# A change to a kernel

A Trainium2 kernel in raw Bass. Each change is traced through the code before it is run; then its result is given, and at the end why.

## The inputs

From the reference program:

~~~python
D_MODEL = 1024
BATCH = 1
SEQ = 256
DEPTH = 2
N_A_LAYERS = DEPTH // 2
N_B_LAYERS = DEPTH - N_A_LAYERS
DIFF_HEADS = 8
DIFF_SUB_DIM = D_MODEL // (2 * DIFF_HEADS)
DIFF_V_DIM = 2 * DIFF_SUB_DIM
SWA_Q_HEADS = 16
SWA_KV_HEADS = 2
SWA_HEAD_DIM = D_MODEL // SWA_Q_HEADS
SWA_GROUP = SWA_Q_HEADS // SWA_KV_HEADS
SWA_KV_WIDTH = SWA_KV_HEADS * SWA_HEAD_DIM
WINDOW = 128
BLOCK = 128
D_FF = 2816
ROPE_THETA = 500000.0
ROT_DIM = SWA_HEAD_DIM // 4
NORM_EPS = 1e-5
kernel_name = "yoco_diffattn_swa_sink_macaron"
_drawn_inputs = setup_inputs
def setup_inputs(seed: int = 0) -> dict:
    key = jax.random.key(seed)
    ks = iter(jax.random.split(key, 40))
    f32 = jnp.float32
    def dense(shape, fan_in):
        return jax.random.normal(next(ks), shape, f32) * (fan_in ** -0.5)
    def gain(shape):
        return 1.0 + 0.02 * jax.random.normal(next(ks), shape, f32)
    def small(shape, s):
        return s * jax.random.normal(next(ks), shape, f32)
    x = jax.random.normal(next(ks), (BATCH, SEQ, D_MODEL), f32)
    offsets = jax.random.randint(next(ks), (BATCH, 1), 0, 4096, dtype=jnp.int32)
    positions = jnp.arange(SEQ, dtype=jnp.int32)[None, :] + offsets
    return {
        "x": x,
        "positions": positions,
        "ln_ffn1": gain((DEPTH, D_MODEL)),
        "ffn1_w_gate": dense((DEPTH, D_MODEL, D_FF), D_MODEL),
        "ffn1_w_up": dense((DEPTH, D_MODEL, D_FF), D_MODEL),
        "ffn1_w_down": dense((DEPTH, D_FF, D_MODEL), D_FF),
        "ln_mix": gain((DEPTH, D_MODEL)),
        "ln_ffn2": gain((DEPTH, D_MODEL)),
        "ffn2_w_gate": dense((DEPTH, D_MODEL, D_FF), D_MODEL),
        "ffn2_w_up": dense((DEPTH, D_MODEL, D_FF), D_MODEL),
        "ffn2_w_down": dense((DEPTH, D_FF, D_MODEL), D_FF),
        "a_w_qkv": dense((N_A_LAYERS, D_MODEL, 3 * D_MODEL), D_MODEL),
        "a_w_o": dense((N_A_LAYERS, D_MODEL, D_MODEL), D_MODEL),
        "a_lambda_q1": small((N_A_LAYERS, DIFF_SUB_DIM), 0.1),
        "a_lambda_k1": small((N_A_LAYERS, DIFF_SUB_DIM), 0.1),
        "a_lambda_q2": small((N_A_LAYERS, DIFF_SUB_DIM), 0.1),
        "a_lambda_k2": small((N_A_LAYERS, DIFF_SUB_DIM), 0.1),
        "a_subln": gain((N_A_LAYERS, DIFF_V_DIM)),
        "b_w_q": dense((N_B_LAYERS, D_MODEL, D_MODEL), D_MODEL),
        "b_b_q": small((N_B_LAYERS, D_MODEL), 0.02),
        "b_sinks": small((N_B_LAYERS, SWA_Q_HEADS), 0.5),
        "b_w_o": dense((N_B_LAYERS, D_MODEL, D_MODEL), D_MODEL),
        "b_b_o": small((N_B_LAYERS, D_MODEL), 0.02),
        "kv_norm": gain((D_MODEL,)),
        "kv_w_k": dense((D_MODEL, SWA_KV_WIDTH), D_MODEL),
        "kv_b_k": small((SWA_KV_WIDTH,), 0.02),
        "kv_w_v": dense((D_MODEL, SWA_KV_WIDTH), D_MODEL),
        "kv_b_v": small((SWA_KV_WIDTH,), 0.02),
        "final_norm": gain((D_MODEL,)),
    }
def setup_inputs(seed=0):
    import zlib
    import numpy as np
    out = dict(_drawn_inputs(seed))
    spreads = {}
    factors = {'ln_ffn1': 4.238,
     'ln_ffn2': 6.343,
     'a_subln': 4.293,
     'b_b_q': 8.0,
     'b_sinks': 28.689,
     'b_b_o': 31.84,
     'kv_norm': 8.0,
     'kv_b_k': 59.708,
     'kv_b_v': 35.688,
     'final_norm': 7.506}
    for name, (base, spread) in spreads.items():
        noise = np.random.default_rng([zlib.crc32(name.encode()), seed]).standard_normal(out[name].shape)
        drawn = base * np.exp(spread * noise) if base else spread * noise
        out[name] = __import__('jax').numpy.asarray(drawn.astype(out[name].dtype))
    for name, factor in factors.items():
        out[name] = (out[name] * factor).astype(out[name].dtype)
    return out
~~~

## The kernel

This version passes the check below. Parts that the changes do not touch are left out, as marked.

~~~python
import math
from contextlib import ExitStack
import numpy as np
import concourse.bass as bass
from concourse import mybir
F32 = mybir.dt.float32
F32R = mybir.dt.float32r
BF16 = mybir.dt.bfloat16
I32 = mybir.dt.int32
ALU = mybir.AluOpType
ACT = mybir.ActivationFunctionType
AX = mybir.AxisListType
P = 128
D = 1024
SEQ = 256
FF = 2816
KT = D // P
NPOS = SEQ // P
BANK = 512
UNIT = 2048
UNITS_HELD = 4
CH = 256
N_CHUNK = FF // CH
# ... lines 24 to 27 left out
H_BLOCKS = N_CHUNK // 2
H_READS = 4
HEADS = 8
HD = 64
ROT = 16
KVW = 128
# ... lines 34 to 36 left out
SCALE = HD ** -0.5
MASKED = -3.0e38
U_FFN1_0 = 0
U_QKV = U_FFN1_0 + FFN_UNITS
U_WO_A = U_QKV + 12
U_FFN2_0 = U_WO_A + 4
U_KV = U_FFN2_0 + FFN_UNITS
U_FFN1_1 = U_KV + 1
U_WQ = U_FFN1_1 + FFN_UNITS
# ... lines 46 to 52 stand in the diff
    def __init__(self):
        self.n = {}
        self.turn = None
        self.per_turn = {}
    def next(self, key):
        self.n[key] = self.n.get(key, 0) + 1
        return self.last(key)
    def last(self, key):
        n = self.n.get(key, 0)
        if self.turn is not None and key in self.per_turn:
# ... lines 63 to 65 left out
        self.turn, self.per_turn, self.before = turn, per_turn, dict(self.n)
    def leave(self, turns):
        for key in set(self.n) | set(self.per_turn):
# ... lines 69 to 71 left out
        self.turn = None
def split_2pi():
    rest, parts = 2 * math.pi, []
    for _ in range(3):
        e = math.floor(math.log2(rest)) - 11
        part = math.floor(rest / 2.0 ** e) * 2.0 ** e
# ... lines 78 to 80 left out
def trunk(nc, a, out):
    with ExitStack() as ctx:
        def sb(name, shape, dt=F32):
            return ctx.enter_context(nc.sbuf_tensor(name, shape, dt))
        def sem(name):
            return ctx.enter_context(nc.semaphore(name))
        raw = sb("raw", [P, UNITS_HELD, UNIT])
        w_hi = sb("w_hi", [P, UNITS_HELD, UNIT], F32R)
        w_lo = sb("w_lo", [P, UNITS_HELD, UNIT], F32R)
        xT_hi = sb("xT_hi", [P, KT, SEQ], F32R)
        xT_lo = sb("xT_lo", [P, KT, SEQ], F32R)
# ... lines 92 to 98 left out
        xn = sb("xn", [P, NPOS, D])
        junk = sb("junk", [P, D], BF16)
        vec = sb("vec", [P, VEC_RING, D])
        silu = sb("silu", [P, NPOS, 2, CH])
        h = sb("h", [P, NPOS, 2 * CH])
        shared = sb("shared", [P, 1536])
# ... lines 105 to 121 left out
        ident = sb("ident", [P, P])
# ... lines 123 to 128 left out
        rstd = sb("rstd", [P, NPOS])
# ... lines 130 to 141 left out
        kT_b = shared[:, 1024:1536].rearrange("p (g s) -> p g s", g=2)
        a_mix = shared[:, 0:1024].rearrange("p (r n) -> p r n", r=2)
        lams = vec[:, 2, 0:4 * HD].rearrange("p (i d) -> p i d", i=4)
        lamp = vec[:, 2, 4 * HD:6 * HD].rearrange("p (i d) -> p i d", i=2)
# ... lines 146 to 151 stand in the diff
        qT = att_2[:, 2 * D:4 * D].rearrange("p (k s) -> p k s", k=HEADS)
        kT_a = [f[:, 4 * D:5 * D].rearrange("p (k s) -> p k s", k=HEADS // 2) for f in (att_1, att_2)]
        pT = att_1[:, 0:2 * D].rearrange("p (r n) -> p r n", r=2)
        kv_xn = [h[:, :, :].rearrange("p a n -> p (a n)"), att_1[:, 2 * KT * SEQ:2 * KT * SEQ + D]]
        probs = [silu[:, :, :, :].rearrange("p a b n -> p (a b n)"),
                 h[:, :, :].rearrange("p a n -> p (a n)")]
        bank = [ctx.enter_context(nc.psum_tensor(f"bank{b}", [P, BANK], F32)) for b in range(8)]
        s_x = [sem(f"s_x{i}") for i in range(NPOS)]
# ... lines 160 to 167 stand in the diff
        s_used = sem("s_used")
        s_filled = sem("s_filled")
        s_read = [sem(f"s_read{b}") for b in range(8)]
# ... lines 171 to 179 left out
        s_turned = [sem(f"s_turned{i}") for i in range(NPOS)]
        s_bounced = [sem(f"s_bounced{i}") for i in range(NPOS)]
        s_hT = [sem(f"s_hT{i}") for i in range(NPOS)]
        s_hT_lo = [sem(f"s_hT_lo{i}") for i in range(NPOS)]
        s_hipart = sem("s_hipart")
        s_ss = sem("s_ss")
        s_rstd = sem("s_rstd")
# ... lines 187 to 201 left out
        def acc(pos, j):
            return 2 * pos + j
        def slot(u):
            return u % UNITS_HELD
        def own(pos):
            return slice(P * pos, P * (pos + 1))
# ... lines 208 to 215 left out
        ROUNDS = rounds(0) + rounds(1)
        NORMS = ["ln_ffn1_0", "ln_mix_0", "ln_ffn2_0", "kv_norm", "ln_ffn1_1", "ln_mix_1", "ln_ffn2_1",
                 "final_norm"]
        def xn_count(name, pos):
            if name in ("kv_norm", "ln_ffn1_1"):
                return NPOS * NORMS.index("kv_norm") + 2 * pos + (1 if name == "kv_norm" else 2)
            return NPOS * NORMS.index(name) + pos + 1
        def rstd_count(name, pos):
            at = NORMS.index("kv_norm" if name == "ln_ffn1_1" else name)
            return NPOS * (at - (at > NORMS.index("ln_ffn1_1"))) + pos + 1
        def xn_of(name, pos):
            return kv_xn[pos] if name == "kv_norm" else xn[:, pos, :]
        def x_banks(name, pos):
            if name in ("kv_norm", "ln_ffn1_1"):
                return (4, 5) if name == "kv_norm" else (6, 7)
            return 4 + 2 * pos, 5 + 2 * pos
# ... lines 232 to 241 left out
            return ROTATED[what] + half_no(pos, j)
        def qk_bank(which, pos, j):
# ... lines 244 to 249 stand in the diff
            n = VECS.index(name)
            return n % VEC_RING, 16 * (n // VEC_RING + 1)
        filled = {}
        FILLED_PER_TURN = 2
        taken = {}
        def in_sbuf(eng, key):
            b, n = taken[key]
# ... lines 257 to 264 stand in the diff
            count = [0]
            def take(b, turn=None):
                if turn is not None:
                    pe.wait_ge(s_read[b], turn + uses[b])
                elif uses[b]:
                    pe.wait_ge(s_read[b], uses[b])
                uses[b] += 1
            def fill(mm, key):
                mm.then_inc(s_filled, 1)
                count[0] += 1
                filled[key] = count[0]
            def note(key, b):
# ... lines 277 to 294 stand in the diff
                    fill(mm, key)
                if half == 1:
                    note((*key, pos), b)
# ... lines 298 to 333 left out
            def transposes(srcs, b, key, turn=None):
                take(b, turn)
                for i, src in enumerate(srcs):
                    mm = nc.tensor.transpose(bank[b][:, P * i:P * (i + 1)], src, ident[:, :])
                fill(mm, key)
                note(key, b)
            def tiles(view, j):
                return [view[:, BANK * j + P * i:BANK * j + P * (i + 1)] for i in range(4)]
            def x_transposes(name, pos):
                pe.wait_ge(s_xn, xn_count(name, pos))
                for j, b in enumerate(x_banks(name, pos)):
                    transposes(tiles(xn_of(name, pos), j), b, ("xT", name, pos, j))
            def x_ready(name, pos):
                for j in range(2):
                    in_sbuf(pe, ("xT", name, pos, j))
            def h_transposes(pos, f):
                b = acc(pos, 0)
                pe.wait_ge(s_read[b], uses[b])
                transposes([h[:, pos, P * i:P * (i + 1)] for i in range(2)], 4 + 2 * pos, ("hT", f, pos))
            def ffn(f, u0, name, next_name):
# ... lines 354 to 359 stand in the diff
                        if name == "ln_ffn1_1":
                            x_transposes("kv_norm", 1)
                        x_transposes(name, 1)
                    columns_pass(u0 + 4 * g + 3, 1, 0, 1, ("gu", f, g, 1), turn)
                    if g == 0:
                        if name == "ln_ffn1_1":
                            kv_pass(1)
                        x_ready(name, 1)
# ... lines 368 to 376 stand in the diff
                assert count[0] - at[0] == FILLED_PER_TURN
                count[0] += FILLED_PER_TURN * (LOOP_TURNS - 1)
                for b in range(8):
                    uses[b] += (uses[b] - at[1][b]) * (LOOP_TURNS - 1)
                turn_of(4)
                gate_up(20, 1, 0, 5)
# ... lines 383 to 388 stand in the diff
                h_read = [uses[4], uses[6] + 1]
                pe.wait_ge(s_hT_lo[0], block_no(f, H_BLOCKS - 1))
# ... lines 391 to 397 stand in the diff
                down((7, 8, 9, 10), 0)
# ... lines 399 to 515 left out
            def q_transposes(pos, j, b):
                pe.wait_ge(s_rope, rotated("q_b", pos, j))
# ... lines 518 to 528 stand in the diff
                    pe.wait_ge(s_rope, rotated(("q_a", "k_a")[which], pos, j))
                    transposes(tiles((q_a, k_a)[which][:, pos, :], j), qk_bank(which, pos, j),
# ... lines 531 to 608 left out
        def _(sp):
            def load(u, parts, turn=None):
                if u >= UNITS_HELD:
# ... lines 612 to 619 stand in the diff
            def h_in(f, pos, g):
                sp.wait_ge(s_bounced[pos], block_no(f, g) * 16)
                src = bounce[pos].rearrange("(a i) (q n) -> q i a n", a=4, q=H_READS)
                for q in range(H_READS):
                    dst = landed[pos][32 * q:32 * (q + 1), :].rearrange("p (a n) -> p a n", a=4)
                    sp.dma_start(dst, src[q]).then_inc(s_hT[pos], 16)
            def ffn(f, u0, w_gate, w_up, w_down, l, *vectors):
                gate = w_gate[l].rearrange("(k p) f -> p k f", p=P)
                up = w_up[l].rearrange("(k p) f -> p k f", p=P)
                def unit(u, half, col, turn=None):
# ... lines 630 to 639 stand in the diff
                        u = u0 + GU_UNITS + i
                        dst = raw[:, slot(u), :].rearrange("p (k n) -> p k n", k=2)
                        load(u, [(dst[:, k, :], view[:, 2 * i + k, :]) for k in range(2)])
# ... lines 643 to 667 left out
            def rows(u0, n, w):
                view = w.rearrange("(k p) n -> p k n", p=P)
                for i in range(n):
                    dst = raw[:, slot(u0 + i), :].rearrange("p (k n) -> p k n", k=2)
                    load(u0 + i, [(dst[:, k, :], view[:, 2 * i + k, :]) for k in range(2)])
            def columns(u0, n_chunks, w):
                view = w.rearrange("(k p) n -> p k n", p=P)
                for c in range(n_chunks):
                    for half in range(2):
                        u = u0 + 2 * c + half
                        dst = raw[:, slot(u), :].rearrange("p (k n) -> p k n", k=4)
                        load(u, [(dst[:, 2 * i:2 * i + 2, :],
# ... lines 680 to 686 stand in the diff
                       "ln_ffn2_1": a["ln_ffn2"][1:2], "final_norm": a["final_norm"].unsqueeze(0)}[name]
                n = VECS.index(name)
                if n == 2:
                    sp.wait_ge(s_lamd, 1)
                elif n >= VEC_RING:
                    before = VECS[n - VEC_RING]
                    if before == "b_b_q":
                        in_sbuf(sp, ("q_b", 1, 1))
                    else:
                        sp.wait_ge(s_xn, xn_count(before, 1))
# ... lines 697 to 704 stand in the diff
            vector("ln_ffn1_1")
            ffn(1, U_FFN2_0, a["ffn2_w_gate"], a["ffn2_w_up"], a["ffn2_w_down"], 0, "ln_mix_1")
            dst = raw[:, slot(U_KV), :].rearrange("p (k g c) -> p k g c", k=KT, g=2)
# ... lines 708 to 714 left out
            sp.wait_ge(s_xn, xn_count("final_norm", 0))
            sp.dma_start(out[0, own(0), :], xn[:, 0, :]).then_inc(s_out, 16)
            for j in range(2):
                cols = slice(BANK * j, BANK * (j + 1))
                sp.wait_ge(s_xn, xn_count("final_norm", 1) + j)
                sp.dma_start(out[0, own(1), cols], xn[:, 1, cols]).then_inc(s_out, 16)
            sp.wait_ge(s_out, 16 * 3)
        @block.gpsimd
        def _(pool):
            t = Tally()
            def link(ins):
                ins.then_inc(s_pool, 1)
                pool.wait_ge(s_pool, t.next("pool"))
# ... lines 728 to 732 left out
            def norm_scale(pos):
                pool.wait_ge(s_ss, t.next("ss"))
                link(nc.gpsimd.tensor_scalar(ms[:, pos:pos + 1], ss[:, pos:pos + 1], 1.0 / D, EPS,
                                             ALU.mult, ALU.add))
# ... lines 737 to 742 stand in the diff
                pool.dma_start(lams[:, i, :], a[name][0:1].to_broadcast([P, HD])).then_inc(s_small, 16)
            pool.dma_start(gsub[:, :], a["a_subln"][0:1].to_broadcast([P, KVW])).then_inc(s_small, 16)
            pool.dma_start(sinks[:, :], a["b_sinks"][0:1].to_broadcast([P, 2 * HEADS])).then_inc(s_small, 16)
# ... lines 746 to 752 stand in the diff
                                    base=0, pattern=[[-1, P]], channel_multiplier=1).then_inc(s_mask, 1)
            for m in (mask_a, mask_b):
                nc.gpsimd.affine_select(out=m[:, 1, :], in_=m[:, 1, :], compare_op=ALU.is_ge, fill=MASKED,
# ... lines 756 to 837 left out
            for pos in range(NPOS):
# ... lines 839 to 841 left out
                for e in range(2):
                    ins = nc.gpsimd.tensor_copy(kdup[:, pos, :, e, :], keys)
# ... lines 844 to 846 left out
            for pos in range(NPOS):
                for j in range(2):
                    in_sbuf(pool, ("q_b", j, pos))
                    cols = slice(BANK * j, BANK * (j + 1))
                    rope(xn[:, pos, cols].rearrange("p (g d) -> p g d", d=HD), HEADS, pos).then_inc(s_rope, 1)
# ... lines 852 to 859 left out
            pool.wait_ge(s_ss, t.next("ss"))
            link(nc.gpsimd.tensor_scalar(ss[:, 1:2], ss_part[:, 0:1], 1.0 / D, EPS, ALU.mult, ALU.add))
            pool.wait_ge(s_ss, t.next("ss"))
            link(nc.gpsimd.tensor_scalar(ms[:, 1:2], ss_part[:, 1:2], 1.0 / D, ss[:, 1:2], ALU.mult, ALU.add))
            nc.gpsimd.tensor_tensor(rstd[:, 1:2], ms[:, 1:2], mhalf[:, 0:1], ALU.pow).then_inc(s_rstd, 1)
        @block.scalar
        def _(act):
            def split(u, turn=None):
# ... lines 868 to 874 stand in the diff
                nc.scalar.activation(w_parts(u)[0], raw[:, slot(u), :], ACT.Copy).then_inc(s_hi, 1)
            t = Tally()
# ... lines 877 to 880 left out
            def square(pos, key=None):
                if key is None:
                    act.wait_ge(s_x[pos], 16)
                else:
                    in_sbuf(act, (*key, pos, 1))
                junk_free()
                t.next("ss")
                nc.scalar.activation(junk[:, :], x[:, pos, :], ACT.Square,
                                     accum_out=ss[:, pos:pos + 1]).then_inc(s_ss, 1)
            def hi_part(dst, b, key, n_tiles=4, turn=None):
                act.wait_ge(s_filled, filled[key] if turn is None else turn * FILLED_PER_TURN + filled[key])
                src = bank[b][:, 0:P * n_tiles].rearrange("p (k s) -> p k s", k=n_tiles)
                nc.scalar.activation(dst, src, ACT.Copy).then_inc(s_hipart, 1)
            def x_hi(name, pos):
                for j, b in enumerate(x_banks(name, pos)):
                    hi_part(x_parts(name)[0][:, 4 * j:4 * j + 4, own(pos)], b, ("xT", name, pos, j))
            def ffn(f, u0, name, aside=None):
                def silu_gate(pos, j, g, turn=None):
                    if pos == 0:
                        n = filled["gu", f, g, j]
                        act.wait_ge(s_filled, n if turn is None else turn * FILLED_PER_TURN + n)
# ... lines 902 to 908 stand in the diff
                    nc.scalar.activation(hT_hi[:, bass.ds((g + turn) * 4, 4), own(pos)].rearrange("p t (q s) -> p t q s", q=4),
                                         landed[pos].rearrange("p (q t s) -> p t q s", q=4, t=4),
                                         ACT.Copy).then_inc(s_hipart, 1)
                def h_last_hi(pos):
                    hi_part(hT_hi[:, FT - 2:FT, own(pos)], 4 + 2 * pos, ("hT", f, pos), 2)
                def turn_of(g, turn=None):
                    if g == 0:
                        if name == "ln_ffn1_1":
                            x_hi("kv_norm", 1)
                        x_hi(name, 1)
                    silu_gate(0, 1, g, turn)
                    split(u0 + 4 * g + 4, turn)
                    split(u0 + 4 * g + 5, turn)
                    if g:
                        h_hi(1, g - 1, 0 if turn is None else turn)
                    else:
                        act.wait_ge(s_rstd, rstd_count(name, 1))
                    silu_gate(1, 0, g, turn)
                    split(u0 + 4 * g + 6, turn)
                    split(u0 + 4 * g + 7, turn)
# ... lines 929 to 949 stand in the diff
                split(u0)
                split(u0 + 1)
                x_hi(name, 0)
# ... lines 953 to 955 left out
            def copy_bank(dst, b, sem_full, n, scale=1.0):
                act.wait_ge(sem_full, n)
                return nc.scalar.activation(dst, bank[b][:, :], ACT.Copy, scale=scale)
            def transposed(dst, b, key):
                copy_bank(dst, b, s_filled, filled[key]).then_inc(s_read[b], 1)
            def exps(layer, pos, r):
# ... lines 962 to 964 left out
                for c, b in enumerate(pair(r)):
                    for i in range(n):
                        head = n * r + i
                        ins = nc.scalar.activation(p[:, i, c, :], bank[b][:, keys * i:keys * (i + 1)], ACT.Exp,
                                                   bias=negm[:, pos, head, c:c + 1], scale=SCALE,
                                                   accum_out=den[:, pos, head, c:c + 1])
                    ins.then_inc(s_read[b], 1)
            def p_transposed(layer, pos, r):
# ... lines 973 to 990 stand in the diff
                nc.scalar.activation(sin2[:, :, 1, :], ang[:, :, :], ACT.Sin).then_inc(s_trig, 1)
# ... lines 992 to 995 left out
            def projection(part, pos, j, dst):
                if part == 0:
                    act.wait_ge(s_rstd, rstd_count("ln_mix_0", pos))
                scale = rstd[:, pos:pos + 1]
                if pos == 0:
                    ins = copy_bank(dst, acc(0, j), s_filled, filled["qkv", part, j], scale)
                else:
                    ins = copy_bank(dst, acc(1, j), s_used, U_QKV + 4 * part + 2 * j + 2, scale)
                ins.then_inc(s_read[acc(pos, j)], 1)
            def qk_transposed(which, pos):
                for j in range(2):
                    dst = qT[:, 4 * j:4 * j + 4, own(pos)] if which == 0 else kT_a[j][:, :, own(pos)]
# ... lines 1008 to 1133 left out
        def _(dve):
# ... lines 1135 to 1138 left out
            def split(u, turn=None):
                if u >= N_UNITS:
                    return
                dve.wait_ge(s_hi, u + 1 if turn is None else turn * UNITS_HELD + (u + 1))
                hi, lo = w_parts(u)
                nc.vector.tensor_tensor(lo, raw[:, slot(u), :], hi.bitcast(F32), ALU.subtract).then_inc(s_lo, 1)
# ... lines 1145 to 1148 left out
            def x_lo(name, pos):
                hi, lo = x_parts(name)
                for j, b in enumerate(x_banks(name, pos)):
                    lo_part(lo[:, 4 * j:4 * j + 4, own(pos)], hi[:, 4 * j:4 * j + 4, own(pos)], b)
            def gained(name, pos, key=None):
                if key is None:
                    dve.wait_ge(s_x[pos], 16)
                else:
                    in_sbuf(dve, (*key, pos, 1))
                v, n = vec_of(name)
                dve.wait_ge(s_vec[v], n)
                nc.vector.tensor_tensor(xn_of(name, pos), x[:, pos, :], vec[:, v, :], ALU.mult).then_inc(s_xn, 1)
            def residual(key, pos, scale, u_last):
# ... lines 1162 to 1165 left out
                for j in range(2):
                    cols = slice(BANK * j, BANK * (j + 1))
                    nc.vector.scalar_tensor_tensor(out=x[:, pos, cols], in0=bank[acc(pos, j)][:, :], scalar=scale,
                                                   in1=x[:, pos, cols], op0=ALU.mult,
                                                   op1=ALU.add).then_inc(s_read[acc(pos, j)], 1)
            def boundary(key, u_last, u0, name, scale=0.5):
# ... lines 1172 to 1179 left out
                gained(name, 1, key)
            def add_bias(dst, pos, b, w, bias):
# ... lines 1182 to 1192 stand in the diff
                    dve.wait_ge(s_read[b], n + turn)
                    nc.vector.transpose(turned[pos].rearrange("p (q t s) -> p t q s", q=4, t=4),
                                        h[:, pos, :].rearrange("p (t q s) -> p t q s", t=4, q=4)
                                        ).then_inc(s_turned[pos], 1)
                def h_lo(pos, g, turn=0):
                    dve.wait_ge(s_hipart, t.next("hipart"))
                    tile = bass.ds((g + turn) * 4, 4)
                    nc.vector.tensor_tensor(hT_lo[:, tile, own(pos)].rearrange("p t (q s) -> p t q s", q=4),
                                            landed[pos].rearrange("p (q t s) -> p t q s", q=4, t=4),
                                            hT_hi[:, tile, own(pos)].rearrange("p t (q s) -> p t q s", q=4).bitcast(F32),
                                            ALU.subtract).then_inc(s_hT_lo[pos], 1)
                def h_last_lo(pos):
                    lo_part(hT_lo[:, FT - 2:FT, own(pos)], hT_hi[:, FT - 2:FT, own(pos)], 4 + 2 * pos, 2)
                def turn_of(g, turn=None):
                    if g == 0:
                        if name == "ln_ffn1_1":
                            x_lo("kv_norm", 1)
                        x_lo(name, 1)
                    mul(0, 1)
                    if g == 0 and name == "ln_ffn1_1":
                        dve.wait_ge(s_filled, filled["kv",])
                        dve.wait_ge(s_rstd, rstd_count("kv_norm", 1))
                        add_bias(kvb[:, 1, :], 1, acc(1, 1), 2 * KVW, bkv[:, :])
                    h_turned(0, g, 0 if turn is None else turn)
                    split(u0 + 4 * g + 4, turn)
                    split(u0 + 4 * g + 5, turn)
                    if g:
                        h_lo(1, g - 1, 0 if turn is None else turn)
                    if g == 0:
                        dve.wait_ge(s_rstd, rstd_count(name, 1))
                    mul(1, 0)
                    split(u0 + 4 * g + 6, turn)
                    split(u0 + 4 * g + 7, turn)
                    mul(1, 1)
# ... lines 1227 to 1235 stand in the diff
                t.leave(LOOP_TURNS)
# ... lines 1237 to 1247 stand in the diff
                heads = slice(n * r, n * (r + 1))
                for c, b in enumerate(pair(r)):
                    dve.wait_ge(s_filled, filled["scores", layer, pos, r, c])
# ... lines 1251 to 1254 left out
                if layer == 0:
                    ins = nc.vector.tensor_scalar(negm[:, pos, heads, :], mx[:, pos, heads, :], -SCALE, None, ALU.mult)
                else:
                    sink = negsink[:, :].rearrange("p (h c) -> p h c", c=2)
                    ins = nc.vector.scalar_tensor_tensor(out=negm[:, pos, heads, :], in0=mx[:, pos, heads, :],
                                                         scalar=-SCALE, in1=sink[:, heads, :],
                                                         op0=ALU.mult, op1=ALU.min)
                ins.then_inc(s_negm, 1)
            def combine(pos, r):
# ... lines 1264 to 1271 left out
                for i in range(n):
                    head = n * r + i
                    ins = nc.vector.scalar_tensor_tensor(out=a_mix[:, r % 2, keys * i:keys * (i + 1)],
# ... lines 1275 to 1294 left out
            def sub_norm(pos, j):
                dve.wait_ge(s_orstd, half_no(pos, j))
                for head in range(4 * j, 4 * j + 4):
                    o = xn[:, pos, KVW * head:KVW * (head + 1)]
                    ins = nc.vector.scalar_tensor_tensor(out=o, in0=o, scalar=orstd[:, pos, head:head + 1],
                                                         in1=gsub[:, :], op0=ALU.mult, op1=ALU.mult)
                ins.then_inc(s_on, 1)
            def o_lo(pos, j):
                lo_part(xT_lo[:, 4 * j:4 * j + 4, own(pos)], xT_hi[:, 4 * j:4 * j + 4, own(pos)], o_bank(pos, j))
            def next_phase(layer, u0, name):
# ... lines 1305 to 1310 left out
                x_lo(name, 0)
                split(u0 + 1)
                residual(("wo", layer), 1, 1.0, u0 - 1)
# ... lines 1314 to 1334 stand in the diff
            x_lo("ln_mix_0", 1)
            for i in range(4, 12):
# ... lines 1337 to 1464 left out
~~~

## The check

Each version is built for the chip and then run in the instruction-level simulator with its race detector on. The run must end, and the outputs must be finite and agree with the reference within bounds. A version can fail by a data race, a semaphore race, a deadlock, NaN or inf, wrong values, a read of memory that it has not written, or a refusal by the build. The simulator fills memory that was never written with NaN and refuses most reads of bytes that still belong to an earlier tile.

## Change 1, to the kernel above

~~~diff
--- before.py
+++ after.py
@@ -46,7 +46,7 @@
 U_WO_B = U_WQ + 4
 U_FFN2_1 = U_WO_B + 4
 N_UNITS = U_FFN2_1 + FFN_UNITS
-VECS = ["ln_ffn1_0", "ln_mix_0", "ln_ffn2_0", "kv_norm", "ln_ffn1_1", "ln_mix_1", "b_b_q",
+VECS = ["ln_mix_0", "ln_ffn2_0", "kv_norm", "ln_ffn1_1", "ln_mix_1", "b_b_q",
         "b_b_o", "ln_ffn2_1", "final_norm"]
 VEC_RING = 3
 class Tally:
@@ -146,6 +146,8 @@
         q_a = att_1[:, 0:2 * D].rearrange("p (t n) -> p t n", t=NPOS)
         k_a = att_1[:, 2 * D:4 * D].rearrange("p (t n) -> p t n", t=NPOS)
         v_a = att_2[:, 0:2 * D].rearrange("p (t n) -> p t n", t=NPOS)
+        first_rows = shared[0:KT, 0:P]
+        first = shared[:, P:P + KT]
         turned = [silu[:, pos, :, :].rearrange("p j n -> p (j n)") for pos in range(NPOS)]
         bounce = nc.dram_tensor("h_bounce", (NPOS, P, BANK), F32).ap()
         landed = [xn[:, pos, 0:BANK] for pos in range(NPOS)]
@@ -160,8 +162,12 @@
         s_pos = sem("s_pos")
         s_small = sem("s_small")
         s_raw = [sem(f"s_raw{i}") for i in range(UNITS_HELD)]
-        s_gate = [sem(f"s_gate{i}") for i in range(UNITS_HELD)]
-        s_gate_hi = sem("s_gate_hi")
+        s_part = [sem(f"s_part{i}") for i in range(2)]
+        s_part_hi = sem("s_part_hi")
+        s_part_lo = sem("s_part_lo")
+        s_first_rows = sem("s_first_rows")
+        s_first = sem("s_first")
+        s_first_lo = sem("s_first_lo")
         s_vec = [sem(f"s_vec{i}") for i in range(VEC_RING)]
         s_hi = sem("s_hi")
         s_lo = sem("s_lo")
@@ -244,6 +250,10 @@
             return acc(1, j) if (which, pos) == (1, 1) else 4 + 2 * (pos if which == 0 else 0) + j
         def o_bank(pos, j):
             return ((acc(0, 0), acc(1, 1)), (4, 6))[pos][j]
+        def silu_of(pos, j, g):
+            if (pos, g) == (1, N_CHUNK // 2):
+                return silu[:, 0, 1, :]
+            return silu[:, pos, j, :]
         def block_no(f, g):
             return H_BLOCKS * f + g + 1
         def vec_of(name):
@@ -257,8 +267,8 @@
             eng.wait_ge(s_read[b], n)
         LOOP_TURNS = 3
         TABLES = 5
-        def half_of(view, u, i):
-            return view[:, u, :].rearrange("p (k g c) -> p k g c", k=4, g=2)[:, :, i, :]
+        def part_of(view, u, i):
+            return view[:, u, UNIT // 2 * i:UNIT // 2 * (i + 1)]
         @block.tensor
         def _(pe):
             uses = [0] * 8
@@ -277,18 +287,22 @@
                 taken[key] = b, uses[b]
             def unit_ready(u, turn=None):
                 pe.wait_ge(s_lo, u + 1 if turn is None else turn * UNITS_HELD + (u + 1))
-            def columns_pass(u, half, pos, j, key, turn=None):
-                if pos == 0:
+            def columns_pass(u, half, pos, j, key, turn=None, part=None):
+                if pos == 0 and part == 0:
+                    pe.wait_ge(s_part_lo, u + 1)
+                elif pos == 0:
                     unit_ready(u, turn)
                 b = acc(pos, j)
-                if half == 0:
+                if half == 0 and part != 1:
                     take(b, turn)
-                for k in range(4):
+                for k in range(4) if part is None else (2 * part, 2 * part + 1):
                     kt = 4 * half + k
                     cols = slice(BANK * k, BANK * (k + 1))
                     for i, (xs, ws) in enumerate(((xT_hi, w_hi), (xT_hi, w_lo), (xT_lo, w_hi))):
                         mm = nc.tensor.matmul(bank[b][:, :], xs[:, kt, own(pos)], ws[:, slot(u), cols],
                                               start=(kt == 0 and i == 0), stop=(kt == KT - 1 and i == 2))
+                if part == 0:
+                    return
                 if pos == 1:
                     mm.then_inc(s_used, 1)
                 elif half == 1:
@@ -354,6 +368,17 @@
                 def gate_up(u, pos, j, g, turn=None):
                     for half in range(2):
                         columns_pass(u0 + u + half, half, pos, j, ("gu", f, g, j), turn)
+                def first_turn():
+                    for u in range(2):
+                        for part in range(2):
+                            for pos in range(NPOS):
+                                if part == 0:
+                                    pe.wait_ge(s_first_lo, 2 * pos + u + 1)
+                                columns_pass(u, u, pos, 0, ("gu", f, 0, 0), part=part)
+                    for u in range(2):
+                        for pos in range(NPOS):
+                            columns_pass(2 + u, u, pos, 1, ("gu", f, 0, 1))
+                    gate_up(4, 0, 0, 1)
                 def turn_of(g, turn=None):
                     columns_pass(u0 + 4 * g + 2, 0, 0, 1, ("gu", f, g, 1), turn)
                     if g == 0:
@@ -368,9 +393,12 @@
                     gate_up(4 * g, 1, 0, g, turn)
                     gate_up(4 * g + 2, 1, 1, g, turn)
                     gate_up(4 * g + 4, 0, 0, g + 1, turn)
-                x_ready(name, 0)
-                gate_up(0, 0, 0, 0)
-                turn_of(0)
+                if f == 0:
+                    first_turn()
+                else:
+                    x_ready(name, 0)
+                    gate_up(0, 0, 0, 0)
+                    turn_of(0)
                 at = count[0], list(uses)
                 with pe.Fori(0, LOOP_TURNS) as turn:
                     turn_of(1, turn)
@@ -383,6 +411,8 @@
                 h_transposes(0, f)
                 def down(ts, pos):
                     for i in ts:
+                        if (pos, i) == (1, 2 * H_BLOCKS - 2):
+                            pe.wait_ge(s_hT_lo[1], block_no(f, H_BLOCKS - 1))
                         if i == DN_UNITS - 1:
                             pe.wait_ge(s_read[4 + 2 * pos], h_read[pos])
                         rows_pass(u0 + GU_UNITS + i, 2 * i, FT, pos, hT_hi, hT_lo, ("down", f))
@@ -391,7 +421,7 @@
                 down((0, 1), 0)
                 h_transposes(1, f)
                 down((2,), 0)
-                pe.wait_ge(s_hT_lo[1], block_no(f, H_BLOCKS - 1))
+                pe.wait_ge(s_hT_lo[1], block_no(f, H_BLOCKS - 2))
                 down((0, 1, 2), 1)
                 down((3, 4, 5, 6), 0)
                 down((3, 4, 5, 6), 1)
@@ -518,11 +548,17 @@
                 transposes(tiles(xn[:, pos, :], j), b, ("qT_b", pos, j))
             def warm(n):
                 for _ in range(n):
-                    nc.tensor.transpose(bank[7][:, 0:P], ident[:, :], ident[:, :])
+                    nc.tensor.transpose(bank[3][:, 0:P], ident[:, :], ident[:, :])
             pe.wait_ge(s_ident, 2)
-            warm(28)
-            x_transposes("ln_ffn1_0", 0)
-            warm(12)
+            warm(4)
+            pe.wait_ge(s_first_rows, 16)
+            fill(nc.tensor.transpose(bank[2][:, 0:KT], first_rows, ident[0:KT, 0:KT]), ("first",))
+            warm(6)
+            for pos in range(NPOS):
+                pe.wait_ge(s_x[pos], 16)
+                for j, b in enumerate(x_banks("ln_ffn1_0", pos)):
+                    transposes(tiles(x[:, pos, :], j), b, ("xT", "ln_ffn1_0", pos, j))
+            warm(20)
             ffn(0, U_FFN1_0, "ln_ffn1_0", "ln_mix_0")
             def qk_transposes(which, pos):
                 for j in range(2):
@@ -612,8 +648,7 @@
                     n = u - UNITS_HELD + 1
                     sp.wait_ge(s_lo, n if turn is None else turn * UNITS_HELD + n)
                 for i, (dst, src) in enumerate(parts):
-                    full = s_gate[u] if u < UNITS_HELD and i == 0 else s_raw[slot(u)]
-                    sp.dma_start(dst, src).then_inc(full, 16)
+                    sp.dma_start(dst, src).then_inc(s_raw[slot(u)], 16)
             def h_out(f, pos, g):
                 sp.wait_ge(s_turned[pos], block_no(f, g))
                 sp.dma_start(bounce[pos], turned[pos]).then_inc(s_bounced[pos], 16)
@@ -630,10 +665,15 @@
                     dst = raw[:, slot(u), :].rearrange("p (k g c) -> p k g c", k=4, g=2)
                     load(u, [(dst[:, :, i, :], w[:, 4 * half:4 * half + 4, bass.ds(col, CH)])
                              for i, w in enumerate((gate, up))], turn)
-                for k in range(8):
+                for u in range(2) if f == 0 else ():
+                    for part in range(2):
+                        full = (s_part, s_raw)[part][u]
+                        dst = part_of(raw, u, part).rearrange("p (k g c) -> p k g c", k=2, g=2)
+                        rows = slice(4 * u + 2 * part, 4 * u + 2 * part + 2)
+                        for i, w in enumerate((gate, up)):
+                            sp.dma_start(dst[:, :, i, :], w[:, rows, 0:CH]).then_inc(full, 16)
+                for k in range(2 if f == 0 else 0, 8):
                     unit(u0 + k, k % 2, CH * (k // 2))
-                    if u0 + k == 2:
-                        load_x(1)
                 def down(*ts):
                     view = w_down[l].rearrange("(k p) n -> p k n", p=P)
                     for i in ts:
@@ -680,7 +720,7 @@
                                   view[:, 4 * half + 2 * i:4 * half + 2 * i + 2, BANK * c:BANK * (c + 1)])
                                  for i in range(2)])
             def vector(name):
-                src = {"ln_ffn1_0": a["ln_ffn1"][0:1], "ln_mix_0": a["ln_mix"][0:1],
+                src = {"ln_mix_0": a["ln_mix"][0:1],
                        "ln_ffn2_0": a["ln_ffn2"][0:1], "kv_norm": a["kv_norm"].unsqueeze(0),
                        "ln_ffn1_1": a["ln_ffn1"][1:2], "ln_mix_1": a["ln_mix"][1:2],
                        "b_b_q": a["b_b_q"][0:1], "b_b_o": a["b_b_o"][0:1],
@@ -697,8 +737,9 @@
                 sp.dma_start(vec[:, n % VEC_RING, :], src.to_broadcast([P, D])).then_inc(s_vec[n % VEC_RING], 16)
             def load_x(pos):
                 sp.dma_start(x[:, pos, :], a["x"][0, own(pos), :]).then_inc(s_x[pos], 16)
+            sp.dma_start(first_rows, a["ln_ffn1"][0, :].rearrange("(k p) -> k p", p=P)).then_inc(s_first_rows, 16)
             load_x(0)
-            vector("ln_ffn1_0")
+            load_x(1)
             ffn(0, U_FFN1_0, a["ffn1_w_gate"], a["ffn1_w_up"], a["ffn1_w_down"], 0, "ln_mix_0", "ln_ffn2_0", "kv_norm")
             columns(U_QKV, 6, a["a_w_qkv"][0])
             rows(U_WO_A, 4, a["a_w_o"][0])
@@ -737,6 +778,7 @@
                 nc.gpsimd.tensor_tensor(rstd[:, pos:pos + 1], ms[:, pos:pos + 1], mhalf[:, 0:1],
                                         ALU.pow).then_inc(s_rstd, 1)
             norm_scale(0)
+            norm_scale(1)
             for pos in range(NPOS):
                 pool.dma_start(pos_i[:, pos:pos + 1], a["positions"][0, own(pos)].unsqueeze(1)).then_inc(s_pos, 16)
             for i, name in enumerate(("a_lambda_q1", "a_lambda_k1", "a_lambda_q2", "a_lambda_k2")):
@@ -746,7 +788,6 @@
             for i, name in enumerate(("kv_b_k", "kv_b_v")):
                 pool.dma_start(bkv[:, KVW * i:KVW * (i + 1)],
                                a[name].unsqueeze(0).to_broadcast([P, KVW])).then_inc(s_small, 16)
-            norm_scale(1)
             for m in (identb[:, :], mask_a[:, :, :], mask_b[:, :, :]):
                 link(nc.gpsimd.memset(m, 0.0))
             nc.gpsimd.affine_select(out=identb[:, :], in_=identb[:, :], compare_op=ALU.not_equal, fill=1.0,
@@ -868,7 +909,7 @@
                 if u >= N_UNITS:
                     return
                 grow = 0 if turn is None else turn
-                act.wait_ge(s_raw[slot(u)], grow * 32 + 32 * (u // UNITS_HELD + 1) - 16)
+                act.wait_ge(s_raw[slot(u)], grow * 32 + 32 * (u // UNITS_HELD + 1))
                 if u >= UNITS_HELD:
                     n = u - UNITS_HELD + 1
                     act.wait_ge(s_used, n if turn is None else turn * UNITS_HELD + n)
@@ -902,7 +943,7 @@
                     else:
                         n = u0 + 4 * g + 2 * j + 2
                         act.wait_ge(s_used, n if turn is None else turn * UNITS_HELD + n)
-                    nc.scalar.activation(silu[:, pos, j, :], bank[acc(pos, j)][:, 0:CH], ACT.Silu,
+                    nc.scalar.activation(silu_of(pos, j, g), bank[acc(pos, j)][:, 0:CH], ACT.Silu,
                                          scale=rstd[:, pos:pos + 1]).then_inc(s_silu, 1)
                 def h_hi(pos, g, turn=0):
                     act.wait_ge(s_hT[pos], (block_no(f, g) + turn) * 16 * H_READS)
@@ -929,21 +970,37 @@
                     silu_gate(1, 1, g, turn)
                     h_hi(0, g, 0 if turn is None else turn)
                     silu_gate(0, 0, g + 1, turn)
+                def first_turn():
+                    silu_gate(0, 0, 0)
+                    act.wait_ge(s_rstd, rstd_count(name, 1))
+                    silu_gate(1, 0, 0)
+                    split(4)
+                    split(5)
+                    split(6)
+                    silu_gate(0, 1, 0)
+                    silu_gate(1, 1, 0)
+                    split(7)
+                    h_hi(0, 0)
+                    silu_gate(0, 0, 1)
                 act.wait_ge(s_rstd, rstd_count(name, 0))
-                silu_gate(0, 0, 0)
-                turn_of(0)
+                if f == 0:
+                    first_turn()
+                else:
+                    silu_gate(0, 0, 0)
+                    turn_of(0)
+                with act.Fori(0, LOOP_TURNS) as turn:
+                    turn_of(1, turn)
                 if aside:
                     aside()
-                with act.Fori(0, LOOP_TURNS) as turn:
-                    turn_of(1, turn)
                 turn_of(4)
                 split(u0 + 24)
                 split(u0 + 25)
-                h_hi(1, 4)
                 silu_gate(1, 0, 5)
                 h_last_hi(0)
                 h_last_hi(1)
-                for i in range(26, 33):
+                split(u0 + 26)
+                h_hi(1, 4)
+                for i in range(27, 33):
                     split(u0 + i)
             def boundary(key, u0, name):
                 square(0, key)
@@ -973,18 +1030,27 @@
                 for c in (1,) if layer == 0 else (0, 1):
                     at = 0 if layer == 0 else BANK * c
                     transposed(pT[:, r % 2, at:at + BANK], pair(r)[c], ("pT", layer, pos, r, c))
+            def split_part(u, i):
+                act.wait_ge((s_part, s_raw)[i][u], 32)
+                nc.scalar.activation(part_of(w_hi, u, i), part_of(raw, u, i), ACT.Copy
+                                     ).then_inc((s_part_hi, s_hi)[i], 1)
+            def first_hi(pos, j):
+                in_sbuf(act, ("xT", "ln_ffn1_0", pos, j))
+                nc.scalar.activation(xT_hi[:, 4 * j:4 * j + 4, own(pos)],
+                                     xn[:, pos, BANK * j:BANK * (j + 1)].rearrange("p (k s) -> p k s", k=4),
+                                     ACT.Copy).then_inc(s_hipart, 1)
+            first_hi(0, 0)
+            first_hi(0, 1)
+            split_part(0, 0)
+            first_hi(1, 0)
+            split_part(0, 1)
+            first_hi(1, 1)
+            split_part(1, 0)
+            split_part(1, 1)
             square(0)
-            def split_half(u, i):
-                act.wait_ge((s_gate, s_raw)[i][u], 16)
-                nc.scalar.activation(half_of(w_hi, u, i), half_of(raw, u, i), ACT.Copy).then_inc((s_gate_hi, s_hi)[i], 1)
-            split_half(0, 0)
-            x_hi("ln_ffn1_0", 0)
-            split_half(0, 1)
-            for u in range(1, UNITS_HELD):
-                split_half(u, 0)
-                split_half(u, 1)
-                if u == 2:
-                    square(1)
+            square(1)
+            split(2)
+            split(3)
             def tables():
                 act.wait_ge(s_fold, 1)
                 nc.scalar.activation(half_sin[:, :, :], ang[:, :, :], ACT.Sin, scale=0.5).then_inc(s_trig, 1)
@@ -1182,11 +1248,11 @@
                 nc.vector.scalar_tensor_tensor(out=dst, in0=bank[b][:, 0:w], scalar=rstd[:, pos:pos + 1], in1=bias,
                                                op0=ALU.mult, op1=ALU.add).then_inc(s_read[b], 1)
             def ffn(f, u0, name):
-                def mul(pos, j):
+                def mul(pos, j, g=0):
                     dve.wait_ge(s_silu, t.next("silu"))
                     b = acc(pos, j)
                     nc.vector.scalar_tensor_tensor(out=h[:, pos, CH * j:CH * (j + 1)], in0=bank[b][:, CH:2 * CH],
-                                                   scalar=rstd[:, pos:pos + 1], in1=silu[:, pos, j, :],
+                                                   scalar=rstd[:, pos:pos + 1], in1=silu_of(pos, j, g),
                                                    op0=ALU.mult, op1=ALU.mult).then_inc(s_read[b], 1)
                 def h_turned(pos, g, turn=0):
                     b, n = taken["gu", f, g, 1, pos]
@@ -1227,9 +1293,28 @@
                     h_turned(1, g, 0 if turn is None else turn)
                     h_lo(0, g, 0 if turn is None else turn)
                     mul(0, 0)
-                dve.wait_ge(s_rstd, rstd_count(name, 0))
-                mul(0, 0)
-                turn_of(0)
+                def first_turn():
+                    dve.wait_ge(s_rstd, rstd_count(name, 0))
+                    mul(0, 0)
+                    split(3)
+                    dve.wait_ge(s_rstd, rstd_count(name, 1))
+                    mul(1, 0)
+                    split(4)
+                    split(5)
+                    split(6)
+                    mul(0, 1)
+                    h_turned(0, 0)
+                    mul(1, 1)
+                    split(7)
+                    h_turned(1, 0)
+                    h_lo(0, 0)
+                    mul(0, 0)
+                if f == 0:
+                    first_turn()
+                else:
+                    dve.wait_ge(s_rstd, rstd_count(name, 0))
+                    mul(0, 0)
+                    turn_of(0)
                 with dve.Fori(0, LOOP_TURNS) as turn:
                     t.enter(turn, {"silu": 4, "hipart": 2})
                     turn_of(1, turn)
@@ -1237,11 +1322,13 @@
                 turn_of(4)
                 split(u0 + 24)
                 split(u0 + 25)
-                h_lo(1, 4)
-                mul(1, 0)
+                dve.wait_ge(s_turned[1], block_no(f, H_BLOCKS - 1))
+                mul(1, 0, 5)
                 h_last_lo(0)
                 h_last_lo(1)
-                for i in range(26, 33):
+                split(u0 + 26)
+                h_lo(1, 4)
+                for i in range(27, 33):
                     split(u0 + i)
             def maxima(layer, pos, r):
                 n, keys = per_bank(pos), P * (pos + 1)
@@ -1314,21 +1401,39 @@
                 split(u0 + 2)
                 split(u0 + 3)
                 gained(name, 1, ("wo", layer))
-            gained("ln_ffn1_0", 0)
-            def split_half(u, i):
-                dve.wait_ge((s_gate_hi, s_hi)[i], u + 1)
-                ins = nc.vector.tensor_tensor(half_of(w_lo, u, i), half_of(raw, u, i),
-                                              half_of(w_hi, u, i).bitcast(F32), ALU.subtract)
-                if i == 1:
-                    ins.then_inc(s_lo, 1)
-            split_half(0, 0)
-            x_lo("ln_ffn1_0", 0)
-            split_half(0, 1)
-            for u in range(1, UNITS_HELD):
-                if u == 3:
-                    gained("ln_ffn1_0", 1)
-                split_half(u, 0)
-                split_half(u, 1)
+            def first_gained(pos, j):
+                b = x_banks("ln_ffn1_0", pos)[j]
+                dve.wait_ge(s_filled, filled["xT", "ln_ffn1_0", pos, j])
+                nc.vector.tensor_tensor(xn[:, pos, BANK * j:BANK * (j + 1)].rearrange("p (k s) -> p k s", k=4),
+                                        bank[b][:, :].rearrange("p (k s) -> p k s", k=4),
+                                        first[:, 4 * j:4 * j + 4].unsqueeze(2).to_broadcast([P, 4, P]),
+                                        ALU.mult).then_inc(s_read[b], 1)
+            def first_lo(pos, j):
+                dve.wait_ge(s_hipart, t.next("hipart"))
+                tile = slice(4 * j, 4 * j + 4)
+                nc.vector.tensor_tensor(xT_lo[:, tile, own(pos)],
+                                        xn[:, pos, BANK * j:BANK * (j + 1)].rearrange("p (k s) -> p k s", k=4),
+                                        xT_hi[:, tile, own(pos)].bitcast(F32), ALU.subtract).then_inc(s_first_lo, 1)
+            def split_part(u, i):
+                dve.wait_ge((s_part_hi, s_hi)[i], u + 1)
+                nc.vector.tensor_tensor(part_of(w_lo, u, i), part_of(raw, u, i), part_of(w_hi, u, i).bitcast(F32),
+                                        ALU.subtract).then_inc((s_part_lo, s_lo)[i], 1)
+            dve.wait_ge(s_filled, filled["first",])
+            nc.vector.tensor_copy(first, bank[2][:, 0:KT]).then_inc(s_first, 1)
+            dve.wait_ge(s_first, 1)
+            first_gained(0, 0)
+            first_gained(0, 1)
+            first_lo(0, 0)
+            first_gained(1, 0)
+            first_lo(0, 1)
+            split_part(0, 0)
+            first_gained(1, 1)
+            first_lo(1, 0)
+            split_part(0, 1)
+            first_lo(1, 1)
+            split_part(1, 0)
+            split_part(1, 1)
+            split(2)
             ffn(0, U_FFN1_0, "ln_ffn1_0")
             boundary(("down", 0), U_QKV - 1, U_QKV, "ln_mix_0")
             dve.wait_ge(s_table, TABLES)
~~~

### Trace

1. Hunks in order.
 - `VECS` loses "ln_ffn1_0", so every index falls by one.
 - `first_rows` and `first` become views of `shared`.
 - `s_gate`/`s_gate_hi` become `s_part`, `s_part_hi`, `s_part_lo`, and three `s_first*` semaphores are added.
 - `silu_of` is new, and `part_of` replaces `half_of`.
 - `columns_pass` gains `part`. The PE gains `first_turn`. The `down` waits on `s_hT_lo[1]` move.
 - `warm` moves to bank 3. The first transposes read `x`, and a small transpose uses bank 2.
 - SP loads units 0 and 1 in parts and loads x earlier. The `vector("ln_ffn1_0")` load goes.
 - Pool runs `norm_scale(1)` earlier.
 - ACT and DVE get new openings, `first_turn` and a reordered tail. Both `gained("ln_ffn1_0", ...)` calls go.

2. `VECS`. Now ln_mix_0=0, ln_ffn2_0=1, kv_norm=2, ln_ffn1_1=3, ln_mix_1=4, b_b_q=5, b_b_o=6, ln_ffn2_1=7, final_norm=8. The lambdas sit in `vec[:, 2, ...]`, and the first vector into slot 2 is index 2, which still does `sp.wait_ge(s_lamd, 1)`. For n=3 the predecessor is ln_mix_0, and for n=8 it is b_b_q, handled by `in_sbuf(sp, ("q_b", 1, 1))`. The pairs are the same as before, so the ring is sound.

3. `first_rows` and `first`. SP fills rows 0..7, `pe.wait_ge(s_first_rows, 16)` guards the read, and bank 2 takes [128, 8]. DVE waits on `filled["first",]`, copies into `first`, then waits `s_first` 1 before reading it. Does the matmul group in bank 2 (acc(1,0)) collide with that copy, given that `uses[2]` is 0 and `take` does not wait? The first pos-1 pass waits `s_first_lo` >= 3, and DVE increments that only after the copy's `s_first` wait. Ordered. What else shares `shared` in this phase stands partly in left-out lines.

4. Opening counts. `first_lo` runs (0,0), (0,1), (1,0), (1,1), giving `s_first_lo` 1..4. The PE waits `2 * pos + u + 1`: u=0 waits 1 and 3, u=1 waits 2 and 4. These match the K halves (unit u covers kt 4u..4u+3, which is j=u). Part 0 at pos 0 waits `s_part_lo` u+1, and part 1 waits `s_lo` u+1 through `unit_ready`. DVE increments these in order. `s_part[u]` receives two DMAs, 32 in all, and `split_part` waits 32; `s_raw[u]` likewise. For units 2 and 3, `split` waits 32*(0+1)=32, fed by two parts. Consistent.

5. Could the opening deadlock? ACT `first_hi` waits `s_read[4..7]`, which comes from DVE `first_gained`, which needs only the PE transposes and `first`. DVE `first_lo(0,0)` needs hipart 1, and ACT's first instruction gives it. The DVE hipart order (00, 01, 10, 11) matches ACT's. DVE `split(2)` needs ACT `split(2)`, which needs only raw data. `mul(0,0)` needs units 0 and 1 and rstd from `square(0)`. ACT `split(4)`, `split(5)` and `split(6)` need `s_used` 1..3, which the PE gives after units 0, 1 and 2 at pos 1. Unit 3 needs `s_lo` 4 from DVE `split(3)`, placed right after `mul(0,0)`. No cycle here.

6. `silu_of(1, 0, 5)` is `silu[:, 0, 1, :]`, inside `turned[0]`. Is SP still sending `turned[0]` when ACT writes there? ACT ran `h_hi(0, 4)` earlier in `turn_of(4)`. That waits `s_hT[0]`, whose DMAs follow `s_bounced[0]`, so the outgoing DMA has finished. DVE `mul(1, 0, 5)` reads the same view, and `s_turned[1]` is waited on before `h[:, 1, 0:CH]` is overwritten. Closed.

7. `s_xn`. The removed lines were `gained("ln_ffn1_0", 0)` and `gained("ln_ffn1_0", 1)`, and `gained` ends `.then_inc(s_xn, 1)`. What replaces those two increments? `first_gained` increments `s_read[b]`, `first_lo` increments `s_first_lo`, and `first_hi` increments `s_hipart`. No added line in the diff increments `s_xn`. On the waiting side, the two waits for ln_ffn1_0 are gone with `x_transposes("ln_ffn1_0", 0)` and the pos-1 call bypassed by `first_turn`.

8. Did the later targets move? `NORMS` still begins "ln_ffn1_0", and no hunk touches it or `xn_count`, which returns `NPOS * NORMS.index(name) + pos + 1`. So ln_mix_0 waits 3 and 4, ln_ffn2_0 waits 5 and 6, kv_norm/ln_ffn1_1 wait 7..10, and final_norm waits 15, 16 and 17.

9. Is there slack in the old counts? Increments before the change: 2 for ln_ffn1_0, 2 each for ln_mix_0 and ln_ffn2_0, 4 for kv_norm with ln_ffn1_1 (10 so far), 2 each for ln_mix_1 and ln_ffn2_1 (14), then final_norm 1 plus 2 column halves, 17 in all. The last target is 16+1=17, an exact fit. After the change the total is 15.

10. Following it to the first block. After FFN 0, DVE's `boundary(("down", 0), ..., "ln_mix_0")` runs `gained` for positions 0 and 1, so `s_xn` reaches at most 2. The PE's `x_transposes("ln_mix_0", 0)` executes `pe.wait_ge(s_xn, 3)`; its call stands in left-out lines, but the function is printed. The next increment would be from ln_ffn2_0, behind the whole mixing block, which needs those transposes. ACT's `x_hi` waits on `s_filled` from the same transposes, and DVE's `x_lo("ln_mix_0", 1)` waits on that ACT work. Nothing can raise the count. SP's `vector("ln_ffn1_1")` also waits `xn_count("ln_mix_0", 1)` = 4, and even the final `sp.wait_ge(s_xn, 17)` exceeds the 15 available.

11. `rstd_count` also uses `NORMS`, but `norm_scale(0)` and `norm_scale(1)` still run for the first norm. Those counts hold, so the mismatch is confined to `s_xn`.

12. Weighing. The opening and the tail order themselves by printed waits. The missing two `s_xn` increments hold on every schedule and stop the PE at the ln_mix_0 transposes. Left-out users of `shared` could hide an earlier race, but no printed line shows one. The forecast is a hang.

Verdict before the run: it deadlocks (chance of passing: 4 in 100).

### Result

The version deadlocked.

~~~text
DeadlockException: Deadlock detected!
simulate(): machine quiescent with 15 timeline(s) still parked — deadlock:
  Core 0: DVE waits for ACT, ACT waits for PE, PE waits for DVE.
  The program has branches, so an instruction said to be still to come may never run.
  Core 0: DVE is stuck at I-6463 (TensorTensor, kernel.py:1214): s_hipart (Sem147) is 16 and must be >= 17. ACT I-5350 (Activation, kernel.py:934) would add 1
~~~

## Trying a fix

Steps 7 to 10 found it. `s_hipart` reaches 16 after FFN 0 (4 opening, 12 inside). The 17th belongs to `ln_mix_0`, position 0: ACT's `hi_part` needs PE transposes, which wait for `s_xn` 3 from DVE, while DVE is parked on 17.

~~~diff
--- before.py
+++ after.py
@@ -225,6 +225,6 @@
         def xn_count(name, pos):
             if name in ("kv_norm", "ln_ffn1_1"):
-                return NPOS * NORMS.index("kv_norm") + 2 * pos + (1 if name == "kv_norm" else 2)
-            return NPOS * NORMS.index(name) + pos + 1
+                return NPOS * (NORMS.index("kv_norm") - 1) + 2 * pos + (1 if name == "kv_norm" else 2)
+            return NPOS * (NORMS.index(name) - 1) + pos + 1
         def rstd_count(name, pos):
             at = NORMS.index("kv_norm" if name == "ln_ffn1_1" else name)
~~~

Every `s_xn` target falls by the two lost increments: `ln_mix_0` waits 1 and 2, the kv pair 5 to 8, `final_norm` 13, 14 and 15, which is exactly the new total. `rstd_count` stays, since both opening norms still increment `s_rstd`. The remaining risk is a left-out wait with a literal count, or a race or wrong value in the phases that the deadlock kept from running; the printed counts there are consistent. Chance of passing: 86 in 100.

The patched version passed the check.

The pass confirms that the lowered targets let the whole run end with the right values; it was not run on a chip. The patch cures the fault, adds no order and gives up nothing of the change. Both returns were tested only together. The first try's cause puts the 17th `s_hipart` at `ln_mix_0`, position 0, and PE at `s_xn` 3 as fact, though both calls stand in left-out lines, so they were likely, not shown.

## Why change 1 failed

Rule, from the code: a `wait_ge` passes only if enough increments of that semaphore can come before it, and `xn_count` derives its absolute targets from a norm's place in `NORMS`, whether or not that norm still increments `s_xn`. In the earlier passing kernel the two `gained("ln_ffn1_0", ...)` calls supplied the first two counts. A chip would hang too (not run): the Trainium skill's page on debugging hangs lists unsatisfiable semaphore waits as a usual cause.

The trace in hindsight. The forecast was right. Steps 7 and 8 decided it, by pairing the lost `s_xn` increments with the unchanged `xn_count`; step 9 and the counts in step 10 agree with the code. Step 7 counts two waits for ln_ffn1_0 but leaves out a third: with the old `VECS`, SP's `vector("kv_norm")` waited for `xn_count("ln_ffn1_0", 1)`. That wait went too, so step 2's pairs are the old ones less that one, and the forecast is untouched. The message's numbers place DVE's stall likely at the position 0 tiles of ln_mix_0, before the `x_lo("ln_mix_0", 1)` that step 10 named. `gained(name, 1, key)` is the last line of `boundary`, so that stall likely came before it. `s_xn` then likely stood at 1, and the next increment would have been position 1 of ln_mix_0, not one from ln_ffn2_0 as step 10 says; the bound of 2 in that step holds, and it is below the 3 that the PE needs. Step 9's total and step 10's PE call rest partly on left-out lines, as does step 3's open question on other users of `shared`. The run got past the opening and, on ACT and DVE, past the last `h_hi` and `h_lo` of the first FFN, which settles steps 3 to 6 as to deadlock there; since the patched version passed with only `xn_count` changed, they hold for the checker.

To carry over. When a change deletes or replaces the instruction that increments a counted semaphore, recompute every later absolute target on it, including those formed by a helper from a name list that the diff leaves alone.
